# A change to a kernel

A Trainium2 kernel in raw Bass. Each change is traced through the code before it is run; then its result is given, and at the end why.

## The inputs

From the reference program:

~~~python
D_MODEL = 1024
BATCH = 1
SEQ = 512
DEPTH = 2
HEAD_DIM = 64
ROPE_DIMS = HEAD_DIM // 4
ROPE_THETA = 500000.0
Q_BLOCK = 128
CONV_W = 3
CONV_WIDTH = 512
DIFF_HEADS = 4
DIFF_V_DIM = 2 * HEAD_DIM
NSA_HEADS = 8
NSA_GROUPS = 2
NSA_HPG = NSA_HEADS // NSA_GROUPS
CMP_BLOCK = 32
CMP_STRIDE = 16
SEL_BLOCK = 64
SEL_TOPK = 16
N_LOCAL_SEL = 2
WINDOW = 512
PHI_HIDDEN = 128
BRANCH_WIDTH = 512
N_BRANCHES = 3
D_FF = 2816
ALPHA = (2 * DEPTH) ** 0.25
BETA = (8 * DEPTH) ** -0.25
LN_EPS = 1e-5
NEG = -1e30
BIG = 1e30
COL_SIZES = (CONV_WIDTH, CONV_WIDTH, CONV_WIDTH,
             DIFF_HEADS * 2 * HEAD_DIM, DIFF_HEADS * 2 * HEAD_DIM, DIFF_HEADS * DIFF_V_DIM,
             NSA_HEADS * HEAD_DIM, 6 * NSA_GROUPS * HEAD_DIM, N_BRANCHES * NSA_HEADS,
             N_BRANCHES * D_MODEL)
D_IN = sum(COL_SIZES)
SPLIT_POINTS = tuple(int(c) for c in np.cumsum(COL_SIZES)[:-1])
N_MIXERS = 2
N_A_LAYERS = (DEPTH + 1) // 2
N_B_LAYERS = DEPTH // 2
RMS_EPS = 1e-6
def setup_inputs(seed=0):
    out = dict(first_inputs(seed))
    for name, value in second_inputs(seed + 1).items():
        if name != "x":
            out[name + "_2"] = value
    return out
def setup_inputs(seed=0):
    import zlib
    import numpy as np
    out = dict(_drawn_inputs(seed))
    spreads = {}
    factors = {'diff_lambda': 2.957,
     'diff_subln': 6.569,
     'ffn_conv_b': 3.234,
     'a_gate_b_2': 8.0,
     'b_w1_2': 8.0,
     'b_w2_2': 8.0,
     'b_a0_2': 3.055,
     'b_a1_2': 3.023,
     'b_a2_2': 3.154,
     'b_gn_b_2': 8.0,
     'nsa_cmp_pos': 4.416,
     'a_conv_b_2': 3.256,
     'a_b_out_2': 3.48}
    for name, (base, spread) in spreads.items():
        noise = np.random.default_rng([zlib.crc32(name.encode()), seed]).standard_normal(out[name].shape)
        drawn = base * np.exp(spread * noise) if base else spread * noise
        out[name] = __import__('jax').numpy.asarray(drawn.astype(out[name].dtype))
    for name, factor in factors.items():
        out[name] = (out[name] * factor).astype(out[name].dtype)
    return out
~~~

## The kernel

This version passes the check below. Parts that the changes do not touch are left out, as marked.

~~~python
import concourse.bass as bass
from concourse import mybir
from concourse.alu_op_type import AluOpType as ALU
from contextlib import ExitStack
import math
import numpy as np
F32 = mybir.dt.float32
F32R = mybir.dt.float32r
ACT = mybir.ActivationFunctionType
AXX = mybir.AxisListType.X
P = 128
S = 512
D = 1024
KT = D // P
ST = S // P
DEPTH = 2
# ... lines 17 to 24 left out
FT = DFF // P
ALPHA = (2 * DEPTH) ** 0.25
# ... lines 27 to 29 left out
RING = 4
CHUNK = 8 * P
C_Z, C_DV, C_VSG, C_PHI, C_MERGE, C_WO, C_UP, C_DOWN = 28, 4, 4, 4, 36, 8, 2 * FT, 24
B_Z = 0
B_VSG = B_Z + C_Z
B_DV = B_VSG + C_VSG
B_PHI = B_DV + C_DV // 2
B_DV2 = B_PHI + C_PHI
B_MERGE = B_DV2 + C_DV // 2
B_WO = B_MERGE + C_MERGE
B_UP = B_WO + C_WO
B_DOWN = B_UP + C_UP
CPL = B_DOWN + C_DOWN
# ... lines 43 to 62 left out
MH, MT = 4, 2
# ... lines 64 to 76 left out
B_LRU = DEPTH * CPL
# ... lines 78 to 87 left out
SPL = CPL - C_PHI
def n_split(c):
    if c < CPL:
        return c if c <= B_PHI else c - C_PHI
    return DEPTH * SPL + sum(min(max(c - b, 0), n) for b, n in SPLIT_RUNS)
# ... lines 93 to 119 left out
def build(nc, a, out, stop=None):
    ctx = ExitStack()
    with ctx:
        def sb(name, shape, dt=F32):
            return ctx.enter_context(nc.sbuf_tensor(name, shape, dt))
        def sem(name):
            return ctx.enter_context(nc.semaphore(name))
        ps = ctx.enter_context(nc.psum_tensor("ps", [P, 8, 512], F32))
# ... lines 128 to 134 left out
        def over(name, first, n, dt=F32):
# ... lines 136 to 138 left out
        X, XL = over("X", 0, KT), over("X_lo", 0, KT, F32R)
        AH = over("source_hi", 8, KT, F32R)
        XH, XHF = AH, AH.bitcast(F32)
# ... lines 142 to 148 left out
        def tiles(*parts):
# ... lines 150 to 154 left out
        YH = tiles(over("Y_hi_a", 28, 4, F32R), over("Y_hi", 16, 8, F32R))
        YLs = tiles(over("Y_lo_a", 44, 4, F32R), over("Y_lo_b", 24, 4, F32R), over("Y_lo_c", 36, 4, F32R))
        RS = sb("RS", [P, S])
# ... lines 158 to 161 left out
        T1 = over("T1", 60, KT)
# ... lines 163 to 183 left out
        AM = sb("AM", [P, 2, 4, 4])
# ... lines 185 to 187 left out
        def cst(name):
            c, n = CCOL[name]
            return CST[:, c:c + n]
# ... lines 191 to 194 left out
        used = sem("used")
# ... lines 196 to 229 left out
        w_hi, w_lo = sem("w_hi"), sem("w_lo")
        sg = sem("sg")
        kv_swap = sem("kv_swap")
        mg = sem("mg")
        x1pre = sem("x1pre")
        x2pre = sem("x2pre")
        x1 = sem("x1")
        up_a = sem("up_a")
# ... lines 238 to 244 stand in the diff
        YC_ADD = LE[:].rearrange("p a b c t -> p (a b c t)")[:, 0:HPG * HD]
        MN = MEMT.rearrange("p t n -> p (t n)").rearrange("p (k s) -> p k s", k=KT)
        CST2 = CST2T.rearrange("p t n -> p (t n)")
        MK = Z[:, 8:12, :].rearrange("p k s -> p (k s)").rearrange("p (k s) -> p k s", k=KT)
        MV = Z[:, 12:16, :].rearrange("p k s -> p (k s)").rearrange("p (k n) -> p k n", k=2)
# ... lines 250 to 260 left out
        for L in range(2):
            wide = Z[:, 24:28, :].rearrange("p k s -> p (k s)") if L == 0 else LT.rearrange("p k s -> p (k s)")
            single = [Y[:, 8, :], Y[:, 9, :], YCF[:, 0, :], YCF[:, 1, :], VSGF[:, 0:S], CST[:, cos0:cos0 + S]] if L == 0 else \
                     [YCF[:, 2, :], YCF[:, 3, :], VSGF[:, S:2 * S], Y[:, 11, :], CST[:, cos0 + S:cos0 + 2 * S], RS[:]]
# ... lines 265 to 290 left out
        rms_sq, rms_var, rms_std, rms_y = [sem(f"rms_{k}") for k in ("sq", "var", "std", "y")]
# ... lines 292 to 312 left out
        kk = {k: sem(f"kk_{k}") for k in ("sq", "sum", "root", "cast", "done")}
        cum = sem("cum")
        mid_e = sem("mid_e")
        ch = [{k: sem(f"ch{L}_{k}") for k in ("exp", "hat", "tr", "tok", "g1", "g2", "g2m", "x0t", "x0", "z", "zm", "x", "xc",
                                              "p", "pc", "u", "uc", "s", "yc", "sc")} for L in range(2)]
        gn = {k: sem(f"gn_{k}") for k in ("center", "sq", "yc", "var", "rk", "bonus", "bout", "root", "cast", "out")}
        block = ctx.enter_context(nc.Block())
        @block.sync
        def _(sp):
            for j in range(RING):
                sp.dma_start(ring[:, j, :], a["weights"][j]).then_inc(landed[j], 16)
                if j < 2:
                    half = slice(j * KT // 2, (j + 1) * KT // 2)
                    sp.dma_start(X[:, half, :], a["x"][:, half, :]).then_inc(x_in[j], 16)
            sp.dma_start(CST[:], a["cst"]).then_inc(cst_in, 16)
# ... lines 328 to 333 left out
            for n in range(0, KT, 2):
                sp.wait_ge(xr2, 6 * KT + n + 2)
                sp.dma_start(out[:, n:n + 2, :], X[:, n:n + 2, :]).then_inc(out_done, 16)
            sp.wait_ge(out_done, KT // 2 * 16)
        @block.tensor
        def _(pe):
# ... lines 340 to 354 left out
            def first_quad(split, bank, hi, lo, ready, base, step=1, banks_free=None):
                for k in range(KT):
                    pe.wait_ge(ready, base + step * (k + 1))
                    for j in range(2):
                        if k == 0:
                            pe.wait_ge(w_lo, split + (j + 1))
                            if banks_free is not None:
                                pe.wait_ge(banks_free[0], banks_free[1] + (j + 1))
                        ins = three(ps[:, bank + j, :], wh(j, k), wl(j, k), tile(hi, k), tile(lo, k), k == 0, k == KT - 1)
                        if k == KT - 1:
                            ins.then_inc(used, 1)
                for j in range(2, RING):
                    if banks_free is not None:
                        pe.wait_ge(banks_free[0], banks_free[1] + (j + 1))
                    product(split + j, j, bank + j, hi, lo)
            def product(split, j, bank, hi, lo):
                pe.wait_ge(w_lo, split + 1)
                for k in range(KT):
                    ins = three(ps[:, bank, :], wh(j, k), wl(j, k), tile(hi, k), tile(lo, k), k == 0, k == KT - 1)
                ins.then_inc(used, 1)
            def tokens(split, j, part, n):
                pe.wait_ge(w_lo, split + 1)
                for t in range(ST):
                    for e in range(2):
                        k, c = 2 * part + e, slice(t * P, t * P + P)
# ... lines 380 to 393 stand in the diff
                if u > 0:
                    pe.wait_ge(at_exp, l * NU + u)
                for m in range(4):
                    if kind == "diff":
# ... lines 398 to 449 left out
            with pe.Fori(0, DEPTH) as l:
                Q = l * (CPL // RING)
                W0 = l * SPL
# ... lines 453 to 545 left out
                for c in range(4):
                    for t in range(ST):
                        ins = nc.tensor.transpose(ps[:, 4 + c, t * P:t * P + P],
                                                  YC[:, t, 2 * c:2 * c + 2, :].rearrange("p h d -> p (h d)"), cst("ident"))
                    ins.then_inc(ytr, 1)
                def branch(b, p, c):
                    pe.wait_ge(w_lo, W0 + (n_split(B_BR) + c + 1))
# ... lines 553 to 558 left out
                    ins.then_inc(used, 1)
                pe.wait_ge(y_lo, l * 12 + 8)
                for b in range(3):
                    if b == 2:
                        pe.wait_ge(y_lo, l * 12 + 12)
# ... lines 564 to 591 stand in the diff
            def rms(i, bank_cols=S):
                for n in range(KT):
                    pe.wait_ge(rms_sq, i * KT + n + 1)
                    src = T[:, n, 0:bank_cols]
                    ins = mm(ps[:, 5, 0:bank_cols], cst("mean"), src, start=(n == 0), stop=(n == KT - 1))
                ins.then_inc(rms_var, 1)
            def gemm(first, tiles, hi, lo, free, base, src, bank=0):
                first_quad(n_split(first), bank, hi, lo, src_lo, src, 1, (free, base))
                if tiles > RING:
                    with pe.Fori(1, tiles // RING) as i:
                        for j in range(RING):
                            pe.wait_ge(free, i * RING + (base + j + 1))
                            product(i * RING + (n_split(first) + j), j, bank + j, hi, lo)
            def tail(l):
# ... lines 606 to 609 left out
                with pe.Fori(0, C_MK // RING) as i:
                    for j in range(RING):
                        pe.wait_ge(mq, i * RING + (l * 16 + 8 + j + 1))
                        pe.wait_ge(w_lo, i * RING + (n_split(B + C_MQ) + j + 1))
# ... lines 614 to 616 left out
                for c in range(C_MV):
                    half, j = c // 4, c % 4
                    pe.wait_ge(w_lo, n_split(B + C_MQ + C_MK + c) + 1)
# ... lines 620 to 769 left out
            with pe.Fori(0, RC) as c:
                for half in range(2):
# ... lines 772 to 817 left out
                    for L in range(2):
                        s, B, o, it = chain(c, half, L)
                        pe.wait_ge(s["xc"], it * (2 * LEVELS + 1) + 2 * LEVELS + 1)
# ... lines 821 to 852 left out
            for n in range(KT):
# ... lines 854 to 860 left out
                if n >= 1:
                    pe.wait_ge(gn["sq"], n)
                    head_sums(4, n - 1, Z[:, 26 + (n - 1) % 2, :]).then_inc(gn["var"], 1)
            pe.wait_ge(gn["sq"], KT)
            head_sums(4, KT - 1, Z[:, 26 + (KT - 1) % 2, :]).then_inc(gn["var"], 1)
# ... lines 866 to 878 left out
        def _(act):
            av = nc.scalar.activation
            def round_chunk(quad, j):
                act.wait_ge(landed[j], quad * 16 + 16)
                av(RH[:, j, :], ring[:, j, :], ACT.Copy).then_inc(w_hi, 1)
            def ahead(quad, j, end=None):
                if end is None or quad * RING + j + 3 < end:
                    round_chunk(quad + (j + 3) // RING, (j + 3) % RING)
            def round_run(quad, before):
# ... lines 888 to 900 stand in the diff
            act.sem_inc(zc, 4)
            act.sem_inc(mg, 4)
            act.sem_inc(x1pre, 4)
            act.sem_inc(x2pre, 4)
# ... lines 905 to 910 left out
            for j in range(RING - 1):
                round_chunk(0, j)
                if j < 2:
                    act.wait_ge(x_in[j], 16)
                    for n in range(j * KT // 2, (j + 1) * KT // 2):
                        av(XH[:, n, :], X[:, n, :], ACT.Copy).then_inc(x0_hi, 1)
            act.wait_ge(cst_in, 16)
            with act.Fori(0, DEPTH) as l:
                C, Q = l * CPL, l * (CPL // RING)
                act.wait_ge(x_ready, l * 16 + 16)
                act.dma_start(PAR[:], a["par"][bass.ds(l, 1)].rearrange("a p c -> (a p) c")).then_inc(par_in, 16)
                with act.Fori(0, C_Z // RING) as i:
                    for j in range(RING):
                        act.wait_ge(used, C + i * RING + (j + 1))
                        ahead(Q + i, j)
                        av(Z[:, bass.ds(i * RING + j, 1), :], ps[:, j:j + 1, :], ACT.Copy).then_inc(zc, 1)
                def passed(c):
                    act.wait_ge(used, C + c + 1)
# ... lines 929 to 932 left out
                for t in range(ST):
                    av(VSG[:, t, :], ps[:, t, 0:VSG_N], ACT.Copy).then_inc(tokc, 1)
# ... lines 935 to 945 left out
                for t in range(ST):
                    av(DV[:, t, :], ps[:, t, :], ACT.Copy).then_inc(tokc, 1)
                act.wait_ge(lam_step, l * 2 + 1)
                av(LAM[:, 2 * HD + 2:2 * HD + 4], LAM[:, 2 * HD:2 * HD + 2], ACT.Exp).then_inc(lam_step, 1)
                def turned(u):
                    W = (UNITS[u][1] + 1) * P
                    for i in range(2):
# ... lines 953 to 956 left out
                        av(PT[:, t % 4, 0:W], ps[:, 4 + t % 2, 0:W], ACT.Copy).then_inc(at_pta, 1)
# ... lines 958 to 966 left out
                def gate(g):
                    act.wait_ge(used, C + B_MERGE + g + 1)
# ... lines 969 to 973 left out
                for u in range(NU):
                    if U_CS <= u < U_SEL:
# ... lines 976 to 979 left out
                        av(SCR[0:NCMP, 2 * (qi % 2):2 * (qi % 2) + 2, :], ps[0:NCMP, 4:6, :], ACT.Copy).then_inc(cs_pt, 1)
# ... lines 981 to 984 left out
                    if u == U_SEL + 3:
                        act.wait_ge(at_out, l * NU + U_SEL)
                        av(SCR[:, 0:4, :], YB.rearrange("p t h d -> p t (h d)"), ACT.Square).then_inc(yb_step, 1)
                        for c in range(4):
                            av(YH[c], Y[:, c, :], ACT.Copy).then_inc(y_hi, 1)
                    if u == U_SEL + 5:
                        act.wait_ge(yb_step, l * 4 + 2)
                        av(MS[:, 1, :], MS[:, 0, :], ACT.Sqrt, bias=cst("eps"), scale=1.0 / P).then_inc(yb_step, 1)
                for c in range(8):
                    act.wait_ge(ytr, l * 8 + c + 1)
                    kw = {"scale": LAM[:, 2 * HD + 6:2 * HD + 7]} if c < 4 else {}
                    av(YH[4 + c], ps[:, c, :], ACT.Copy, **kw).then_inc(y_hi, 1)
                for c in range(12):
                    act.wait_ge(used, C + B_BR + c + 1)
                    ahead(Q + (B_BR + c) // RING, c % RING)
                for n in range(KT):
                    act.wait_ge(mg, l * 24 + 4 + 16 + n + 1)
                    av(MR[n], M[n], ACT.Copy).then_inc(m_hi, 1)
# ... lines 1003 to 1008 stand in the diff
                        act.wait_ge(up_h, l * FT + i * 2 + (e + 1))
                        for v in range(2):
                            j = 2 * e + v
                            act.wait_ge(used, C + B_UP + i * RING + (j + 1))
                            ahead(Q + B_UP // RING + i, j)
                            f = i * 2 + (e + v * FT)
                            av(T1[:, j, :], ps[:, j, :], ACT.Identity, bias=PAR[:, bass.ds(f + PCOL["up_b"][0], 1)],
# ... lines 1016 to 1025 stand in the diff
                    if ready is not None:
                        act.wait_ge(ready, base + n + 1)
                    av(T[:, n, 0:cols], src[:, n, :], ACT.Square).then_inc(rms_sq, 1)
                act.wait_ge(rms_var, i + 1)
                if i == 1:
                    act.wait_ge(rms_y, NORMED[0])
                av(RS[:, 0:cols], ps[:, 5, 0:cols], ACT.Sqrt, bias=par2("rms_eps")).then_inc(rms_std, 1)
            def rms_out(i):
                act.wait_ge(rms_var, i + 1)
                av(RS[:], ps[:, 5, :], ACT.Sqrt, bias=par2("rms_eps")).then_inc(rms_std, 1)
            def copies(first, tiles, dst, at, done, func=ACT.Copy, cols=S, bias=None, bank=0, split=True, end=None):
                def quad(i):
                    for j in range(RING):
                        act.wait_ge(used, i * RING + (first + j + 1))
                        if split:
                            ahead(i + first // RING, j, end)
                        kw = {} if bias is None else {"bias": PAR2[:, bass.ds(i * RING + (bias + j), 1)]}
                        av(dst[:, bass.ds(i * RING + (at + j), 1), :], ps[:, bank + j:bank + j + 1, 0:cols], func, **kw).then_inc(done, 1)
                with act.Fori(0, tiles // RING - (end is not None)) as i:
# ... lines 1045 to 1047 left out
            def rounded(hi, src, ready, base):
                for n in range(KT):
                    act.wait_ge(ready, base + n + 1)
                    av(hi[:, n, :], src[:, n, :], ACT.Copy).then_inc(src_hi, 1)
            def tail(l):
                B = B_TAIL0 if l == 0 else B_TAIL1
                act.wait_ge(rms_y, NORMED[1])
                av(MNH, MN, ACT.Copy).then_inc(mem_hi, 1)
# ... lines 1056 to 1059 left out
                for c in range(C_MV):
                    act.wait_ge(used, B + C_MQ + C_MK + c + 1)
                    ahead((B + C_MQ + C_MK + c) // RING, c % RING)
                    if c % RING == RING - 1:
                        half = c // RING
                        for t in range(2):
                            av(MV[:, t, half * 512:half * 512 + 512], ps[:, 4 + 2 * half + t, :], ACT.Copy).then_inc(mv, 1)
                def exps(qi):
# ... lines 1068 to 1070 left out
                    for h in range(MH):
                        ins = av(MP[:, qi % 2, h, :], ps[:, 2 * (qi % 2) + h // 2, (h % 2) * S2:(h % 2) * S2 + S2], ACT.Exp,
                                 bias=AM[:, qi % 2, 1, h:h + 1], scale=(MT * P) ** -0.5, accum_out=AM[:, qi % 2, 2, h:h + 1])
                    ins.then_inc(m_exp, 1)
                exps(0)
                for qi in range(ST):
                    if qi + 1 < ST:
                        exps(qi + 1)
                    for kb in range(2):
                        act.wait_ge(m_tr, l * 2 * ST + 2 * qi + kb + 1)
                        av(Z[:, 16 + kb:24:2, qi * P:qi * P + P],
                           ps[:, 4 + 2 * (qi % 2) + kb, :].rearrange("p (h q) -> p h q", h=MH), ACT.Copy).then_inc(m_pt, 1)
                for c in range(KT):
                    act.wait_ge(m_o, l * KT + c + 1)
                    av(AH[:, c, :], ps[:, c % 4, :], ACT.Copy).then_inc(src_hi, 1)
# ... lines 1086 to 1117 left out
            def lru_gates(*chunks):
                for c in chunks:
                    act.wait_ge(used, B_LRU + C_LRU_IN + c + 1)
                    for b in range(4):
                        n = (c % 2) * 4 + b
                        av((Y if c < 2 else T)[:, n, :], ps[:, 4 * (c % 2) + b, :], ACT.Sigmoid,
                           bias=par2("gate_b", (c // 2) * KT + n, 1)).then_inc(lru_gate, 1)
# ... lines 1125 to 1165 left out
            for n in range(KT):
                if n == 4:
                    act.wait_ge(kk["sum"], KT)
                    av(ROWS, ps[0:NHR, 4, :], ACT.Sqrt).then_inc(kk["root"], 1)
                act.wait_ge(used, B_R + n + 1)
                av(Z[:, n, :], ps[:, (B_R + n) % 4, :], ACT.Copy).then_inc(rkv, 1)
            act.wait_ge(cum, KT)
            av(MID[:, 1:3], MID[:, 1:3], ACT.Exp, scale=-K0).then_inc(mid_e, 1)
            act.wait_ge(kk["done"], KT)
            with act.Fori(0, RC) as c:
                for half in range(2):
                    def lane(L):
                        return ch[L], LANES[L], 4 * L, 2 * (2 * half + L), c * 2 + half
                    for L in range(2):
# ... lines 1180 to 1185 left out
                        av(B["x"][:, 0:2, :], Z[:, 16 + n0:18 + n0, bass.ds(c * P, P)], ACT.Copy).then_inc(s["exp"], 1)
                    for L in range(2):
# ... lines 1188 to 1190 left out
                        av(B["vtok"].rearrange("p n c -> p (n c)"), ps[:, o + 1, 0:2 * P], ACT.Copy).then_inc(s["tok"], 1)
                    for L in range(2):
                        s, B, o, n0, it = lane(L)
                        act.wait_ge(s["x0"], it + 1)
                        av(B["x"].rearrange("p q t -> p (q t)"), ps[:, o + 2, :], ACT.Copy).then_inc(s["xc"], 1)
                    for v in range(LEVELS):
                        for L in range(2):
                            s, B, o, n0, it = lane(L)
                            for e, t in enumerate(("x", "xt")):
                                act.wait_ge(s["x"], it * (2 * LEVELS) + 2 * v + e + 1)
                                av(B[t].rearrange("p q t -> p (q t)"), ps[:, o + 1 + e, :], ACT.Copy).then_inc(s["xc"], 1)
# ... lines 1202 to 1207 left out
                    for L in range(2):
                        s, B, o, n0, it = lane(L)
                        act.wait_ge(s["u"], it + 1)
                        av(B["pu"][:, 1].rearrange("p q i -> p (q i)"), ps[:, o + 2, 0:4 * HD], ACT.Copy).then_inc(s["uc"], 1)
                    for L in range(2):
                        s, B, o, n0, it = lane(L)
                        act.wait_ge(s["s"], it + 2)
                        av(T[:, n0:n0 + 2, bass.ds(c * P, P)], ps[:, o + 3, 0:2 * P].rearrange("p (n t) -> p n t", n=2),
                           ACT.Copy).then_inc(s["yc"], 1)
            round_run((B_RWKV + C_RKV + C_LORA + C_G2) // RING, B_RWKV + C_RKV + C_LORA + C_G2 - 1)
            for n in range(KT):
                act.wait_ge(gn["center"], n + 1)
                if n >= 2:
                    act.wait_ge(gn["var"], n - 1)
                av(Z[:, 26 + n % 2, :], ps[:, n % 2, :], ACT.Square).then_inc(gn["sq"], 1)
                av(T[:, n, :], ps[:, n % 2, :], ACT.Copy).then_inc(gn["yc"], 1)
            act.wait_ge(gn["var"], KT)
            av(ROWS, ps[0:NHR, 4, :], ACT.Sqrt, bias=par2("gn_eps")[0:NHR], scale=1.0 / HD).then_inc(gn["root"], 1)
# ... lines 1226 to 1229 left out
        @block.vector
        def _(dve):
            v = nc.vector
            tt, ts, stt = v.tensor_tensor, v.tensor_scalar, v.scalar_tensor_tensor
            def remainder(lo, whole, hi, done, each=1):
# ... lines 1235 to 1259 stand in the diff
                v.tensor_reduce(AM[:, u % 2, 0, :], ps[:, 0:4, 0:W], AXX, ALU.max)
                dve.drain()
                ts(AM[:, u % 2, 1, :], AM[:, u % 2, 0, :], -SCALE, None, ALU.mult).then_inc(at_max, 1)
            def factors(l, u):
                kind, qi, which = UNITS[u]
# ... lines 1265 to 1268 left out
                if kind == "diff":
                    ts(AM[:, u % 2, 3, 1:4:2], AM[:, u % 2, 3, 1:4:2], LAM[:, 2 * HD + 5:2 * HD + 6], None, ALU.mult)
                    dve.drain()
                    for i in range(2):
                        b = (u % 2) * 4 + 2 * i
                        ts(PROB[:, b + 1, 0:W], PROB[:, b + 1, 0:W], AM[:, u % 2, 3, 2 * i + 1:2 * i + 2], None, ALU.mult)
                    dve.drain()
                    for i in range(2):
                        b = (u % 2) * 4 + 2 * i
                        ins = stt(PROB[:, b, 0:W], PROB[:, b, 0:W], AM[:, u % 2, 3, 2 * i:2 * i + 1], PROB[:, b + 1, 0:W], ALU.mult, ALU.add)
# ... lines 1279 to 1289 left out
            def outputs(l, u):
# ... lines 1291 to 1295 left out
                else:
# ... lines 1297 to 1301 left out
                    tt(y, y, o, ALU.add).then_inc(at_out, 1)
# ... lines 1303 to 1307 left out
            v.tensor_copy(CONST_R[:, P:2 * P], cst("maskneg")).then_inc(const_r, 1)
            with dve.Fori(0, DEPTH) as l:
                C = l * CPL
# ... lines 1311 to 1314 left out
                v.tensor_reduce(LAM[:, 2 * HD:2 * HD + 2], LAM[:, 0:2 * HD].rearrange("p (a d) -> p a d", a=2), AXX, ALU.add).then_inc(lam_step, 1)
# ... lines 1316 to 1373 left out
                tt(csf, csf, CM[:, 0, :].unsqueeze(2).to_broadcast([P, ST * NH, NCMP]), ALU.subtract).then_inc(cs_step, 1)
# ... lines 1375 to 1386 left out
                def compressed_output(qi):
                    dve.wait_ge(cs_av, l * ST + qi + 1)
                    tt(YC[:, qi], ps[:, 6, :].rearrange("p (h d) -> p h d", h=NH),
                       CM[:, 3, qi * NH:qi * NH + NH].unsqueeze(2).to_broadcast([P, NH, HD]), ALU.mult).then_inc(cs_out, 1)
                compressed_sums()
                for u in range(NU):
# ... lines 1393 to 1399 left out
                    if u == U_SEL + 4:
                        dve.wait_ge(yb_step, l * 4 + 1)
                        v.tensor_reduce(MS[:, 0, :], SCR[:, 0:4, :].rearrange("p t (h d) -> p (t h) d", h=DH), AXX, ALU.add).then_inc(yb_step, 1)
# ... lines 1403 to 1405 left out
                    if u == U_SEL + 6:
# ... lines 1407 to 1410 left out
                        tt(ybf, ybf, MS[:, 1, :].unsqueeze(2).to_broadcast([P, ST * DH, P]), ALU.mult).then_inc(yb_step, 1)
                for c in range(8):
                    dve.wait_ge(y_hi, l * 12 + 4 + c + 1)
                    hi = YH[4 + c].bitcast(F32)
                    if c < 4:
                        stt(YLs[4 + c], ps[:, c, :], LAM[:, 2 * HD + 6:2 * HD + 7], hi, ALU.mult, ALU.subtract).then_inc(y_lo, 1)
                    else:
                        remainder(YLs[4 + c], ps[:, c, :], hi, y_lo)
                for b in range(3):
                    for n in range(KT):
                        g = GATES[b * KT + n]
                        dve.wait_ge(sg, l * NGATE + b * KT + n + 1)
                        dve.wait_ge(used, C + B_BR + b * 4 + n // 2 + 1)
                        ins = tt(g, g, ps[:, n % 4, :], ALU.mult)
                        if b > 0:
                            dve.drain()
                            ins = tt(M[n], M[n], g, ALU.add)
                        ins.then_inc(mg, 1)
# ... lines 1429 to 1441 stand in the diff
                        for b in range(2):
                            j = 2 * e + b
                            dve.wait_ge(up_a, l * C_UP + i * RING + (j + 1))
                            f = i * 2 + (e + b * FT)
                            for k in (1, 0):
                                y = T1[:, j, 2 - k:S]
                                ins = stt(y, ps[:, j, 0:S - 2 + k], PAR[:, bass.ds(f + (PCOL["up_w"][0] + k * 2 * FT), 1)], y, ALU.mult, ALU.add)
# ... lines 1449 to 1452 left out
                        dve.wait_ge(up_g, l * FT + i * 2 + (e + 1))
                        t = bass.ds(i * 2 + e, 1)
                        tt(FH[:, t, :], T1[:, 4 + e:5 + e, :], T1[:, 2 * e + 1:2 * e + 2, :], ALU.mult)
                        dve.drain()
# ... lines 1457 to 1469 stand in the diff
                v.reciprocal(RS[:, 0:cols], RS[:, 0:cols])
                dve.drain()
            def rms(i, src, dst, gain, cols=S):
                inverse_root(i, cols)
                for n in range(KT):
                    stt(dst[:, n, :], src[:, n, :], gain[:, n:n + 1], RS[:, 0:cols], ALU.mult, ALU.mult).then_inc(rms_y, 1)
            def square_sum(n):
                if n == 0:
                    tt(RS[:], N[:, n, :], N[:, n, :], ALU.mult)
                else:
# ... lines 1480 to 1482 left out
                    ins = tt(RS[:], RS[:], TMP[1], ALU.add)
# ... lines 1484 to 1489 left out
            def residual(i, gain):
                inverse_root(i)
                for n0 in range(0, KT, 2):
# ... lines 1493 to 1495 left out
                    for n in (n0, n0 + 1):
                        tt(X[:, n, :], X[:, n, :], T[:, n, :], ALU.add).then_inc(xr2, 1)
                dve.drain()
            def rms_split(i, gain, base):
                inverse_root(i)
                for t in range(KT + 2):
                    if t < KT:
                        stt(N[:, t, :], X[:, t, :], gain[:, t:t + 1], RS[:], ALU.mult, ALU.mult).then_inc(rms_y, 1)
                    if t >= 2:
                        remainders(NL, N, base, t - 2, t - 1)
            def remainders(lo, whole, base, first=0, end=KT):
                for n in range(first, end):
                    dve.wait_ge(src_hi, base + n + 1)
                    remainder(lo[:, n, :], whole[:, n, :], XHF[:, n, :], src_lo)
            def gain(l, i):
                return par2("ln", (l * 6 + i) * KT, KT)
            def tail(l):
# ... lines 1513 to 1515 left out
                def maxima2(qi):
# ... lines 1517 to 1520 left out
                    ts(AM[:, qi % 2, 1, :], AM[:, qi % 2, 0, :], -((MT * P) ** -0.5), None, ALU.mult).then_inc(m_max, 1)
                maxima2(0)
                for qi in range(ST):
# ... lines 1524 to 1529 left out
                    tt(p, p, AM[:, qi % 2, 3, :].unsqueeze(2).to_broadcast([P, MH, S2]), ALU.mult).then_inc(m_p, 1)
# ... lines 1531 to 1683 left out
            with dve.Fori(0, RC) as c:
                for half in range(2):
# ... lines 1686 to 1716 left out
                    for L in range(2):
# ... lines 1718 to 1724 left out
                        tt(st, st, MID[:, 2, n0:n0 + 2, bass.ds(c, 1)].to_broadcast([P, 2, HD]), ALU.mult).then_inc(s["sc"], 1)
                    dve.drain()
            def bonus_in(n):
                if n >= 2:
                    dve.wait_ge(gn["bonus"], n - 1)
                stt(Z[:, 24 + n % 2, :], Z[:, n, :], par2("r_k", n, 1), Z[:, 8 + n, :], ALU.mult, ALU.mult).then_inc(gn["rk"], 1)
# ... lines 1731 to 1739 left out
            for n in range(KT):
                dve.wait_ge(gn["yc"], n + 1)
                dve.wait_ge(gn["cast"], n + 1)
                stt(T[:, n, :], T[:, n, :], par2("gn_g", n, 1), ps[:, 5 + n % 2, :], ALU.mult, ALU.mult)
                dve.drain()
                stt(T[:, n, :], T[:, n, :], par2("gn_b", n, 1), Z[:, 16 + n, :], ALU.add, ALU.add)
                dve.drain()
                tt(Y[:, n, :], T[:, n, :], ps[:, [7, 0][n % 2], :], ALU.mult).then_inc(gn["out"], 1)
            remainders(YL, Y, SRC["rwo"])
# ... lines 1749 to 1752 left out
        def _(pool):
            def remainder(split, j):
                pool.wait_ge(w_hi, split + 1)
                nc.gpsimd.tensor_tensor(RL[:, j, :], ring[:, j, :], RH[:, j, :].bitcast(F32), ALU.subtract).then_inc(w_lo, 1)
            def remainders(split, quads):
# ... lines 1758 to 1771 stand in the diff
def _blocks(w, nk):
    t = _tiles(w)
    t = np.concatenate([t, np.zeros((t.shape[0], P, nk - t.shape[2], P), w.dtype)], axis=2) if nk > t.shape[2] else t
    return t.reshape(t.shape[0], P, nk * P)
def _rows(w):
# ... lines 1777 to 1901 left out
~~~

## The check

Each version is built for the chip and then run in the instruction-level simulator with its race detector on. The run must end, and the outputs must be finite and agree with the reference within bounds. A version can fail by a data race, a semaphore race, a deadlock, NaN or inf, wrong values, a read of memory that it has not written, or a refusal by the build. The simulator fills memory that was never written with NaN and refuses most reads of bytes that still belong to an earlier tile.

## Change 1, to the kernel above

~~~diff
--- before.py
+++ after.py
@@ -238,7 +238,14 @@
         up_c = sem("up_c")
         up_g = sem("up_g")
         up_h = sem("up_h")
-        ln = {k: sem(f"ln_{k}") for k in ("mean", "xc", "sq", "var", "std", "y", "hi")}
+        ln = {k: sem(f"ln_{k}") for k in ("dve", "xc", "sums", "act", "pool", "y", "hi")}
+        LN_FIRST, LN_SUM, LN_VAR = 1, 2, 3
+        LN_SHIFT, LN_MEAN, LN_SQMEAN = 1, 2, 3
+        LN_ACT, LN_MSQ, LN_MCOPY, LN_STD = KT + 3, KT + 1, KT + 2, KT + 3
+        LN_POOL, LN_QADD = KT - 2 + RING, KT - 2
+        SQ = [T1[:, 4, :], T1[:, 5, :]]
+        QSUM, SHIFT, MEAN = T1[:, 6, :], T1[:, 7, :], T1[:, 7, :]
+        JUNK = sb("JUNK", [P, 1])
         PAR2 = sb("PAR2", [P, NPAR2])
         LRU = sb("LRU", [P, 4, KT])
         MID = sb("MID", [P, 3, KT, RC])
@@ -380,14 +387,19 @@
                         ins = three(ps[:, t, 0:n], XH[:, k, c], XL[:, k, c], RH[:, j, e * 512:e * 512 + n],
                                     RL[:, j, e * 512:e * 512 + n], k == 0, k == KT - 1)
                 ins.then_inc(used, 1)
-            def layer_norm(l, i, pre, pre_base):
+            def shift(l, i):
+                pe.wait_ge(ln["dve"], (l * 2 + i) * 3 + LN_FIRST)
+                mm(ps[:, 4, :], cst("mean"), X[:, 0, :], start=True, stop=True).then_inc(ln["sums"], 1)
+            def layer_norm(l, i):
                 s, at = ln, l * 2 + i
-                pe.wait_ge(pre, l * KT + pre_base + KT)
-                mm(ps[:, 4, :], cst("mean"), RS[:], start=True, stop=True).then_inc(s["mean"], 1)
-                for n in range(KT):
-                    pe.wait_ge(s["sq"], at * KT + n + 1)
-                    ins = mm(ps[:, 5, :], cst("mean"), T1[:, n, :], start=(n == 0), stop=(n == KT - 1))
-                ins.then_inc(s["var"], 1)
+                pe.wait_ge(s["dve"], at * 3 + LN_SUM)
+                mm(ps[:, 4, :], cst("mean"), RS[:], start=True, stop=False)
+                pe.wait_ge(s["pool"], at * LN_POOL + LN_QADD)
+                mm(ps[:, 5, :], cst("mean"), QSUM, start=True, stop=False)
+                pe.wait_ge(s["xc"], at * KT + KT)
+                mm(ps[:, 4, :], cst("mean"), X[:, KT - 1, :], start=False, stop=True).then_inc(s["sums"], 1)
+                pe.wait_ge(s["act"], at * LN_ACT + KT)
+                mm(ps[:, 5, :], cst("mean"), SQ[(KT - 1) % 2], start=False, stop=True).then_inc(s["sums"], 1)
             def scores(l, u):
                 kind, qi, which = UNITS[u]
                 W = (qi + 1) * P
@@ -564,28 +576,31 @@
                     for p in range(4):
                         branch(b, p, 4 * b + p)
                 first_quad(W0 + n_split(B_WO), 0, MR, ML, m_lo, l * KT)
+                shift(l, 0)
                 for j in range(RING):
-                    pe.wait_ge(x1pre, l * KT + RING + (j + 1))
+                    pe.wait_ge(x1pre, l * RING + RING + (j + 1))
                     product(W0 + (n_split(B_WO) + RING + j), j, j, MR, ML)
-                layer_norm(l, 0, x1pre, 4)
+                layer_norm(l, 0)
                 first_quad(W0 + n_split(B_UP), 0, XH, XL, x1, l * KT, 1, (up_c, l * C_UP))
                 with pe.Fori(1, C_UP // RING) as i:
                     for j in range(RING):
                         pe.wait_ge(up_c, l * C_UP + i * RING + (j + 1))
                         product(W0 + i * RING + (n_split(B_UP) + j), j, j, XH, XL)
-                with pe.Fori(0, 2) as i:
+                for i in range(2):
+                    if i == 1:
+                        shift(l, 1)
                     for n in range(4):
                         pe.wait_ge(up_c, l * C_UP + C_UP + n + 1)
-                        pe.wait_ge(x2pre, l * KT + i * 4 + (n + 1))
+                        pe.wait_ge(x2pre, l * RING + (i * RING + n + 1))
                         for c in range(3):
                             f = 3 * n + c
                             pe.wait_ge(up_h, l * FT + min(8 * c + 8, FT) + 2)
-                            pe.wait_ge(w_lo, W0 + i * 12 + (n_split(B_DOWN) + f + 1))
+                            pe.wait_ge(w_lo, W0 + (i * 12 + n_split(B_DOWN) + f + 1))
                             for k in range(8 * c, min(8 * c + 8, FT)):
                                 ins = three(ps[:, n, :], wh(f % RING, k - 8 * c), wl(f % RING, k - 8 * c), FHR[:, k, :], FL[:, k, :],
                                             k == 0, k == FT - 1)
                             ins.then_inc(used, 1)
-                layer_norm(l, 1, x2pre, 4)
+                layer_norm(l, 1)
             def rms_out(i):
                 pe.wait_ge(rms_sq, i * KT + KT)
                 mm(ps[:, 5, :], cst("mean"), RS[:], start=True, stop=True).then_inc(rms_var, 1)
@@ -888,13 +903,20 @@
                 act.wait_ge(used, before)
                 for j in range(RING - 1):
                     round_chunk(quad, j)
+            def squared(l, i, n):
+                at = l * 2 + i
+                act.wait_ge(ln["xc"], at * KT + n + 1)
+                if n >= 2:
+                    act.wait_ge(ln["pool"], at * LN_POOL + max(1, n - 2))
+                av(SQ[n % 2], X[:, n, :], ACT.Square).then_inc(ln["act"], 1)
             def layer_norm(l, i, bias):
                 s, at = ln, l * 2 + i
-                for n in range(KT):
-                    act.wait_ge(s["xc"], at * KT + n + 1)
-                    av(T1[:, n, :], X[:, n, :], ACT.Square).then_inc(s["sq"], 1)
-                act.wait_ge(s["var"], at + 1)
-                av(RS[:], ps[:, 5, :], ACT.Sqrt, bias=cst("eps")).then_inc(s["std"], 1)
+                av(JUNK[:], cst("eps"), ACT.Sqrt)
+                act.wait_ge(s["sums"], at * 3 + LN_MEAN)
+                av(SQ[KT % 2], ps[:, 4, :], ACT.Square).then_inc(s["act"], 1)
+                av(MEAN, ps[:, 4, :], ACT.Copy).then_inc(s["act"], 1)
+                act.wait_ge(s["dve"], at * 3 + LN_VAR)
+                av(RS[:], QSUM, ACT.Sqrt, bias=cst("eps")).then_inc(s["act"], 1)
                 for n in range(KT):
                     act.wait_ge(s["y"], at * KT + n + 1)
                     av(XH[:, n, :], X[:, n, :], ACT.Identity, bias=par(bias, n, 1)).then_inc(s["hi"], 1)
@@ -1003,6 +1025,8 @@
                 for c in range(C_WO):
                     act.wait_ge(used, C + B_WO + c + 1)
                     ahead(Q + (B_WO + c) // RING, c % RING)
+                    for n in range(RING) if c == RING - 1 else (c,) if c >= RING else ():
+                        squared(l, 0, n)
                 layer_norm(l, 0, "ln1_b")
                 with act.Fori(0, C_UP // RING) as i:
                     for e in range(2):
@@ -1016,10 +1040,12 @@
                                scale=PAR[:, bass.ds(f + (PCOL["up_w"][0] + 2 * 2 * FT), 1)]).then_inc(up_a, 1)
                         act.wait_ge(up_c, l * C_UP + i * RING + (2 * e + 5))
                         av(T1[:, 4 + e, :], T1[:, 2 * e, :], ACT.Gelu).then_inc(up_g, 1)
-                with act.Fori(0, C_DOWN // RING) as i:
-                    for j in range(RING):
-                        act.wait_ge(used, C + B_DOWN + i * RING + (j + 1))
-                        ahead(Q + B_DOWN // RING + i, j)
+                for c in range(C_DOWN):
+                    act.wait_ge(used, C + (B_DOWN + c + 1))
+                    ahead(Q + (B_DOWN + c) // RING, c % RING)
+                    if c % 3 == 2 and c // 3 >= RING - 1:
+                        for n in range(RING) if c // 3 == RING - 1 else (c // 3,):
+                            squared(l, 1, n)
                 layer_norm(l, 1, "ln2_b")
             def rms(i, src, ready, base, cols=S):
                 for n in range(KT):
@@ -1235,25 +1261,58 @@
                 tt(lo, whole, hi, ALU.subtract).then_inc(done, each)
             def layer_norm(l, i, gain, bias, done, each):
                 s, at = ln, l * 2 + i
-                dve.wait_ge(s["mean"], at + 1)
-                for n in range(KT):
-                    tt(X[:, n, :], X[:, n, :], ps[:, 4, :], ALU.subtract).then_inc(s["xc"], 1)
-                dve.wait_ge(s["std"], at + 1)
+                def less(*tiles):
+                    for n in tiles:
+                        tt(X[:, n, :], X[:, n, :], ps[:, 4, :], ALU.subtract)
+                dve.wait_ge(s["sums"], at * 3 + LN_MEAN)
+                less(0, 1)
+                dve.wait_ge(s["act"], at * LN_ACT + LN_MSQ)
+                dve.wait_ge(s["sums"], at * 3 + LN_SQMEAN)
+                tt(QSUM, ps[:, 5, :], SQ[KT % 2], ALU.subtract).then_inc(s["dve"], 1)
+                less(2, 3)
+                dve.wait_ge(s["act"], at * LN_ACT + LN_STD)
                 v.reciprocal(RS[:], RS[:])
                 dve.drain()
                 for t in range(KT + 2):
+                    if RING <= t < KT:
+                        dve.wait_ge(s["pool"], at * LN_POOL + (LN_QADD + t - RING + 1))
                     if t < KT:
                         stt(X[:, t, :], X[:, t, :], par(gain, t, 1), RS[:], ALU.mult, ALU.mult).then_inc(s["y"], 1)
                     if t >= 2:
                         n = t - 2
                         dve.wait_ge(s["hi"], at * KT + n + 1)
                         stt(XL[:, n, :], X[:, n, :], par(bias, n, 1), XHF[:, n, :], ALU.add, ALU.subtract).then_inc(done, each)
-            def whole_residual(x, xl, xh, out, done):
-                stt(x, xl.bitcast(F32), ALPHA, out, ALU.mult, ALU.add)
-                dve.drain()
-                stt(x, xh, ALPHA, x, ALU.mult, ALU.add)
-                dve.drain()
-                tt(RS[:].unsqueeze(1), RS[:].unsqueeze(1), x, ALU.add).then_inc(done, 1)
+            def whole_residual(l, i, ready, each, done):
+                s, at = ln, l * 2 + i
+                xl = XL.bitcast(F32)
+                for n in range(RING):
+                    dve.wait_ge(used, ready + each * (n + 1))
+                    stt(X[:, n, :], xl[:, n, :], ALPHA, ps[:, n, :], ALU.mult, ALU.add).then_inc(done, 1)
+                    dve.drain()
+                    ins = stt(X[:, n, :], XHF[:, n, :], ALPHA, X[:, n, :], ALU.mult, ALU.add)
+                    if n == 0:
+                        ins.then_inc(s["dve"], 1)
+                dve.wait_ge(s["sums"], at * 3 + LN_SHIFT)
+                ts(SHIFT, ps[:, 4, :], float(KT), None, ALU.mult)
+                dve.drain()
+                for n in range(RING):
+                    tt(X[:, n, :], X[:, n, :], SHIFT, ALU.subtract).then_inc(s["xc"], 1)
+                dve.drain()
+                tt(RS[:], X[:, 0, :], X[:, 1, :], ALU.add)
+                for n in range(RING, KT):
+                    stt(X[:, n, :], xl[:, n, :], ALPHA, SHIFT, ALU.mult, ALU.subtract)
+                    dve.drain()
+                    stt(X[:, n, :], XHF[:, n, :], ALPHA, X[:, n, :], ALU.mult, ALU.add)
+                    if n == RING:
+                        tt(RS[:], RS[:], X[:, 2, :], ALU.add)
+                        dve.drain()
+                    ins = tt(RS[:], RS[:], X[:, n - 1, :], ALU.add)
+                    if n == KT - 1:
+                        ins.then_inc(s["dve"], 1)
+                    dve.drain()
+                    dve.wait_ge(used, ready + each * (n + 1))
+                    tt(X[:, n, :], X[:, n, :], ps[:, n - RING, :], ALU.add).then_inc(s["xc"], 1)
+                    dve.drain()
             def maxima(l, u):
                 W = (UNITS[u][1] + 1) * P
                 dve.wait_ge(at_sc, l * NU + u + 1)
@@ -1429,13 +1488,7 @@
                 for n in range(KT):
                     dve.wait_ge(m_hi, l * KT + n + 1)
                     remainder(ML[n], M[n], MR[n].bitcast(F32), m_lo)
-                v.memset(RS[:], 0.0)
-                with dve.Fori(0, 2) as i:
-                    for j in range(RING):
-                        dve.wait_ge(used, C + B_WO + i * RING + (j + 1))
-                        t = bass.ds(i * RING + j, 1)
-                        whole_residual(X[:, t, :], XL[:, t, :], XHF[:, t, :], ps[:, j:j + 1, :], x1pre)
-                dve.drain()
+                whole_residual(l, 0, C + B_WO, 1, x1pre)
                 layer_norm(l, 0, "ln1_g", "ln1_b", x1, 1)
                 with dve.Fori(0, C_UP // RING) as i:
                     for e in range(2):
@@ -1457,13 +1510,7 @@
                         v.tensor_copy(FHR[:, t, :], FH[:, t, :])
                         dve.drain()
                         remainder(FL[:, t, :], FH[:, t, :], FHRF[:, t, :], up_h)
-                v.memset(RS[:], 0.0)
-                with dve.Fori(0, 2) as i:
-                    for n in range(4):
-                        dve.wait_ge(used, C + B_DOWN + i * 12 + 3 * (n + 1))
-                        t = bass.ds(i * 4 + n, 1)
-                        whole_residual(X[:, t, :], XL[:, t, :], XHF[:, t, :], ps[:, n:n + 1, :], x2pre)
-                dve.drain()
+                whole_residual(l, 1, C + B_DOWN, 3, x2pre)
                 layer_norm(l, 1, "ln2_g", "ln2_b", x_ready, 2)
             def inverse_root(i, cols=S):
                 dve.wait_ge(rms_std, i + 1)
@@ -1758,14 +1805,41 @@
                 with pool.Fori(0, quads) as i:
                     for j in range(RING):
                         remainder(split + i * RING + j, j)
+            def layer_norm(l, i, first, each):
+                s, at = ln, l * 2 + i
+                for n in range(KT):
+                    for c in range(each * n, each * n + each):
+                        remainder(l * SPL + (n_split(first) + 3 + c), (c + 3) % RING)
+                    for t in (1, 2, 3) if n == 3 else (n,) if 3 < n < KT - 1 else ():
+                        pool.wait_ge(s["act"], at * LN_ACT + t + 1)
+                        nc.gpsimd.tensor_tensor(QSUM, SQ[0] if t == 1 else QSUM, SQ[t % 2], ALU.add).then_inc(s["pool"], 1)
+                        pool.drain()
+                pool.wait_ge(s["act"], at * LN_ACT + LN_MCOPY)
+                for n in range(RING, KT):
+                    nc.gpsimd.tensor_tensor(X[:, n, :], X[:, n, :], MEAN, ALU.subtract).then_inc(s["pool"], 1)
+            def several(split, chunks):
+                for n, c in enumerate(chunks):
+                    remainder(split + n, c % RING)
+            several(0, range(RING - 1))
             with pool.Fori(0, DEPTH) as l:
                 W0 = l * SPL
-                remainders(W0, B_DV // RING)
+                several(W0 + (RING - 1), (RING - 1,))
+                remainders(W0 + RING, B_DV // RING - 1)
                 for c in (B_DV, B_DV + 1, B_DV2, B_DV2 + 1):
                     remainder(W0 + n_split(c), c % RING)
-                remainders(W0 + n_split(B_MERGE), (CPL - B_MERGE) // RING)
+                remainders(W0 + n_split(B_MERGE), (B_WO - B_MERGE) // RING)
+                several(W0 + n_split(B_WO), range(RING - 1))
+                layer_norm(l, 0, B_WO, 1)
+                several(W0 + n_split(B_UP + RING - 1), (RING - 1,))
+                remainders(W0 + n_split(B_UP + RING), C_UP // RING - 1)
+                several(W0 + n_split(B_DOWN), range(RING - 1))
+                layer_norm(l, 1, B_DOWN, 3)
             for first, n in SPLIT_RUNS:
-                remainders(n_split(first), n // RING)
+                if first == B_LRU:
+                    several(n_split(first) + RING - 1, (RING - 1,))
+                    remainders(n_split(first) + RING, n // RING - 1)
+                else:
+                    remainders(n_split(first), n // RING)
 def _tiles(w):
     k, n = w.shape
     return w.reshape(k // P, P, n // P, P).transpose(2, 1, 0, 3)
~~~

### Trace

1. The diff, in order.
- Names: `ln` gets the keys dve, xc, sums, act, pool, y, hi. SQ, QSUM and SHIFT/MEAN alias T1 tiles 4 to 7. JUNK is a new [P,1] tile.
- PE: `shift` writes bank 4. `layer_norm` accumulates banks 4 and 5 from RS, QSUM, X[7] and SQ[1]. x1pre and x2pre thresholds become `l * RING`. The down loop becomes Python.
- ACT: `squared`, mean square, MEAN copy and Sqrt. WO and down loops interleave squares.
- DVE: new `layer_norm` and `whole_residual`.
- Pool: chunk remainders interleaved with QSUM adds, then mean subtraction on X[4..7]. Split order is offset by three chunks.

2. Counts per norm, at = 2l+i. DVE increments `dve` at n=0, at the last RS add and after QSUM: 3. PE increments `sums` in shift and at two stops: 3. ACT gives 8 squares, MSQ 9, MCOPY 10, STD 11 = LN_ACT. Pool adds t=1,2,3 at n=3, then 4, 5, 6, giving 6 = LN_QADD, and four subtractions give 10 = LN_POOL. All match, and each semaphore has one incrementing engine.

3. x1pre starts at 4 through `act.sem_inc` and gains 4 per layer. PE waits `l * RING + RING + (j + 1)`: 5..8 at l=0, 9..12 at l=1. The increment sits on the stt that reads bank n, so the second half cannot overwrite it early. x2pre waits at l=0 are 1..4 (seed), then 5..8; at l=1 they are 5..8, then 9..12. The second half's bank reads carry no x1pre increment; the next PE writes wait for x1 or x_ready, which come after them.

4. Is the arithmetic still a layer norm? SHIFT is 8 times the bank 4 value, subtracted from every tile. X[0..3] are shifted in place; X[4..7] become ALPHA*xl - SHIFT, plus ALPHA*xh, plus the bank. RS takes X0+X1, then X2 and X3 at n=4, X4, X5 and X6 at n=5, 6, 7. X7 enters by PE. QSUM covers squares 0 to 6, SQ[1] holds square 7. Variance is bank 5 minus squared mean, then eps in the Sqrt. A common shift cancels. Values hold.

5. DVE dependencies: drains stand between the two stts on one X tile, before shifted X is read, after SHIFT is written, and between RS adds. At n=4 the first RS tt is followed by a drain before `RS + X[2]`. X and XL share slots 0 to 7, so `xl[:, n]` is read and replaced in place; X[4..7] are replaced before `used`, but the PE reads of XL ended in earlier products already ordered by `used`.

6. Square slots. Square 2 waits pool 1, square 3 pool 1, square 4 pool 2, square 5 pool 3, square 7 pool 5. Square 7 reuses SQ[1], last read by add t=5, the fifth. Square 4 reuses SQ[0], read by t=2, the second. Mean square overwrites SQ[0], whose reader t=6 is covered because PE waits pool 6 before the matmul that raises LN_MEAN. Closed.

7. Overwriting QSUM: PE reads it into bank 5 and DVE waits LN_SQMEAN first. MEAN over SHIFT: the last SHIFT read is the n=7 stt, before the LN_SUM increment, which precedes LN_MEAN. The next SHIFT write follows DVE's wait for pool 10. RS: PE has finished reading it before ACT's Sqrt, through sums, then dve LN_VAR.

8. X hazards: DVE `less(0, 1)` starts at LN_MEAN, after pool 6, hence after squares 0 to 6. Pool writes X[4..7] after MCOPY, which follows ACT's square of X[7] and PE's read. DVE waits pool 7 to 10 at t=4..7. Pool operands are all SBUF, as MEAN is a copy; legal for GpSimd.

9. Bank 4 is read by DVE `less` and by ACT Square and Copy, both released by LN_MEAN. `less(2, 3)` waits for ACT only through MSQ, so it can overlap the Copy. The Trainium skill's PSUM page counts read against read on one bank and quadrant as a collision. As data no write is involved, so a detector that orders writes against other accesses has nothing to report; whether the simulator flags two readers is not shown. This remains an open risk.

10. Bank writes. The shift matmul on bank 4 at l,0 follows the y_lo 12 wait, covering DVE and ACT readers of banks 4 to 7. LN_SUM puts DVE's SHIFT read before the RS matmul. The open groups on banks 4 and 5 are in separate banks, so neither start clears the other's bits.

11. Deadlock, WO. Pool c=0..3 supplies chunks 3..6 before the adds. ACT at c=3 rounds chunk 6, then squares 0 to 3; square 0 needs xc, which needs shift, which PE issues after first_quad. Square 2 needs pool 1, which needs squares 0 and 1. PE chunk 4 needs x1pre 5 and chunk 4, both done. At c=7 ACT rounds UP chunk 2 before square 7, and Pool takes it before MCOPY. No cycle.

12. Deadlock, down. At c=11 ACT rounds chunk 14 then squares. Pool at n=3 has taken 12, 13, 14 before its adds. PE issues shift before chunk 12. At n=4 Pool takes 15, 16, 17, then square 4 from c=14. At n=7 it takes 24, 25, 26, the next layer's first three, rounded by ACT before square 7. Closed.

13. Split order: B_WO=76, B_UP=84, B_DOWN=128, CPL=152, SPL=148. WO norm covers 3..10, then UP 3, then 10 quads. Down ends at index 150; the next layer resumes at W0+3, then seven quads to 31. After layer 1, B_LRU=304 follows directly and resumes at 3. That B_LRU heads SPLIT_RUNS is on lines left out.

14. T1[4..7] are now written while WO products still read MR and ML; the slots of M, MR and ML are left out, so no overlap can be shown. For down, T1[4] and T1[5] were last read by DVE before up_h, which PE awaited. JUNK adds four bytes of payload, written only by ACT.

15. Forecast: counts, slots and chunk order all close. The riskiest new access is Pool's in-place write of X[4..7], closed by MCOPY and the waits up to pool 10. Residual doubt lies in the two readers of bank 4 and the unseen slots of MR and ML. The version is expected to pass.

Verdict before the run: it passes the check (chance of passing: 73 in 100).

### Result

The version failed with a data race.

~~~text
PsumBankConflict: PSUM bank conflict (core 0): Activation READ(ps) and the earlier DVE READ(ps) both use PSUM bank 4, partitions 0-31, and nothing orders them: the earlier instruction is DVE instruction #417 and engine Activation is only synchronized with DVE instructions through #415.
Prior Instruction I-15006 : DVE TensorTensor out=[dt.float32@X_51_set+512:[[4096, 128], [1, 512]]] in=[dt.float32@X_51_set+512:[[4096, 128], [1, 512]], dt.float32@ps_set+2048:[[4096, 128], [1, 512]]] op=AluOpType.subtract 
Current Instruction I-11284 : ACT Activation wait:S[ln_sums]>=R[Activation_tmp_11281] out=[dt.float32@T1_76_set+2048:[[4096, 128], [1, 512]]] in=[dt.float32@ps_set+2048:[[4096, 128], [1, 512]], 0, 1, 0] func=ActivationFunctionType.Square  update:S[ln_act]++1
~~~

## Trying a fix

Step 9 of the trace found this open risk. The current instruction is ACT's mean `Square`; the prior one, DVE #417, is `less(0, 1)` on `X[1]`, both reading bank 4. DVE must wait for `LN_MCOPY`, past both ACT reads, which also covers `less(2, 3)`.

~~~diff
--- before.py
+++ after.py
@@ -1266,6 +1266,6 @@
                         tt(X[:, n, :], X[:, n, :], ps[:, 4, :], ALU.subtract)
                 dve.wait_ge(s["sums"], at * 3 + LN_MEAN)
+                dve.wait_ge(s["act"], at * LN_ACT + LN_MCOPY)
                 less(0, 1)
-                dve.wait_ge(s["act"], at * LN_ACT + LN_MSQ)
                 dve.wait_ge(s["sums"], at * 3 + LN_SQMEAN)
                 tt(QSUM, ps[:, 5, :], SQ[KT % 2], ALU.subtract).then_inc(s["dve"], 1)
~~~

ACT's tenth increment follows its `Square` and `Copy`, so every bank 4 read by `less` comes after both; the count also covers the old `LN_MSQ` wait. ACT reaches it from `LN_MEAN` alone, before it needs `LN_VAR`, so no cycle arises. No count or space changes. What remains is a fault after this point in the norm, such as Pool's in-place subtraction or the second layer's chunk order, which the stop may have hidden. Chance of passing: 84 in 100.

The patched version passed the check.

The run confirms that waiting for `LN_MCOPY` orders both ACT reads before every bank 4 read of `less`, and the check finds no second fault behind it; the patched version was not run on a chip. The patch cures the fault. It gives up the overlap of `less(0, 1)` with ACT's `Square` and `Copy`, and the `QSUM` subtraction now waits for the `Copy` as well, which it does not need.

## Why change 1 failed

The deciding rule is that two engines may not read one PSUM bank and quadrant at once. The check enforces it by refusing two such reads that nothing orders, and the Trainium skill's PSUM page agrees: a ScalarE read against a VectorE read raised `PSUM_COLLISION`, with status 1004 and mostly wrong data. A chip is exposed to that whenever the two reads overlap in time; neither version was run on one.

Before the change DVE alone read the mean from bank 4, while ACT's Sqrt read bank 5.

The trace in hindsight. Step 9 cited the skill's read-against-read rule and then weighed the pair as data: "a detector that orders writes against other accesses has nothing to report". It left open whether the simulator flags two readers. The result shows that the check reports such a pair as a data race.

Step 9 also said that `LN_MEAN` releases both engines. That alone settles `less(0, 1)` against the Square, but the step went on to spell out only `less(2, 3)` against the Copy. Step 15 then called Pool's in-place write of `X[4..7]` the riskiest new access, reduced the bank 4 hazard to "residual doubt" and forecast a pass; the run stopped at bank 4.

Step 8 tested `less(0, 1)` only for its writes to X and did not test its PSUM operand. The counts in steps 2 and 13 hold on recount: `LN_ACT` 11, `LN_POOL` 10, `SPL` 148, and a last down split index of 150. The patched version leaves them unchanged.

To carry over. When a change gives a PSUM bank and quadrant a second reading engine, look for a semaphore, or a chain of them, that orders the two readers against each other. A shared wait on the PE producer does not do that, and two reads at the same time collide just as a read and a write do.
